# A change to a kernel

A Trainium2 kernel in Tile for eight cores. Each change is traced through the code before it is run; then its result is given, and at the end why.

## The inputs

From the reference program:

~~~python
D_MODEL = 1024
BATCH = 1
SEQ = 2048
DEPTH = 1
GRID_W = 64
CTX_LEN = 256
N_HEADS = 16
N_KV_HEADS = 4
HEAD_DIM = D_MODEL // N_HEADS
Q_GROUP = N_HEADS // N_KV_HEADS
WINDOW = 128
BLOCK = 128
ROPE_THETA = 10000.0
N_POOL_GROUPS = 4
POOL_WINDOWS = (2, 4, 8, 16)
POOL_WIDTH = D_MODEL // 2
POOL_GROUP_DIM = POOL_WIDTH // N_POOL_GROUPS
Q_WIDTH = N_HEADS * HEAD_DIM
KV_WIDTH = N_KV_HEADS * HEAD_DIM
N_BRANCHES = 2
GATE_WIDTH = N_BRANCHES * D_MODEL
IN_WIDTH = Q_WIDTH + 2 * KV_WIDTH + POOL_WIDTH + GATE_WIDTH
D_FF = 4 * D_MODEL
N_MOD = 6
ALPHA = (2.0 * DEPTH) ** 0.25
BETA = (8.0 * DEPTH) ** -0.25
LN_EPS = 1e-6
NEG_INF = -1e30
kernel_name = "hybrid_pool_swa_dit_block"
_first_inputs = setup_float32
_narrow_inputs = setup_float32
~~~

The reference program's inputs, by name, type and shape, before any split over the cores:

~~~text
x: bfloat16 [1, 2048, 1024]
c: bfloat16 [1, 1024]
ctx: bfloat16 [1, 256, 1024]
c_ctx: bfloat16 [1024]
w_ada: bfloat16 [1, 1024, 6144]
b_ada: bfloat16 [1, 6144]
w_in: bfloat16 [1, 1024, 4096]
w_attn_branch: bfloat16 [1, 1024, 1024]
w_pool: bfloat16 [1, 4, 128, 256]
pool_scale: bfloat16 [1, 1024]
attn_sink: bfloat16 [1, 16]
w_out: bfloat16 [1, 1024, 1024]
ln1_g: bfloat16 [1, 1024]
ln1_b: bfloat16 [1, 1024]
w_mlp_in: bfloat16 [1, 1024, 4096]
w_mlp_out: bfloat16 [1, 4096, 1024]
ln2_g: bfloat16 [1, 1024]
ln2_b: bfloat16 [1, 1024]
~~~

## The kernel

This version passes the check below.

~~~python
import math
import ml_dtypes
import numpy as np
import concourse.bass as bass
from concourse import mybir
F32 = mybir.dt.float32
BF = mybir.dt.bfloat16
ACT = mybir.ActivationFunctionType
OP = mybir.AluOpType
ET = mybir.EngineType
D = 1024
ALPHA = 2.0 ** 0.25
EPS = 1e-6
NC = 8
ROWS = 256
GROUPS = [list(range(NC))]
def input_shard_spec():
    return {}
def _tables():
    bf = ml_dtypes.bfloat16
    d = np.arange(128) % 64
    half, dd = d // 32, d % 32
    inv = 1.0 / (10000.0 ** ((dd % 16) / 16.0))
    sign = np.where(dd < 16, -1.0, 1.0)
    cs = np.zeros((NC, 128, 2, 512), np.float64)
    for p in range(NC):
        pos = np.clip(np.arange(512) + p * ROWS - 128, 0, 2047)
        coord = np.where(half[:, None] == 0, (pos // 64)[None], (pos % 64)[None])
        ang = coord * inv[:, None]
        cs[p, :, 0] = np.cos(ang)
        cs[p, :, 1] = np.sin(ang) * sign[:, None]
    sq = np.zeros((128, 2, 128))
    sq[:, 0] = np.eye(128)
    partner = np.where(dd < 16, np.arange(128) + 16, np.arange(128) - 16)
    sq[partner, 1, np.arange(128)] = 1.0
    j, i = np.arange(128)[:, None], np.arange(128)[None]
    mk = np.zeros((NC, 128, 2, 2, 128))
    mk[:, :, :, 0] = (j >= i)[None, :, None]
    mk[:, :, :, 1] = (j <= i)[None, :, None]
    mk[0, :, 0, 0] = 0.0
    mk[NC - 1, :, 1, 1] = 0.0
    ic = np.zeros((NC, 4, ROWS))
    t = np.arange(2048)
    for g, w in enumerate((2, 4, 8, 16)):
        cnt = np.clip(t + w // 2, 0, 2048) - np.clip(t - w // 2, 0, 2048)
        ic[:, g] = (1.0 / cnt).reshape(NC, ROWS)
    fl = np.ones((NC, 2))
    fl[0, 0] = 0.0
    fl[NC - 1, 1] = 0.0
    sel = np.zeros((8, 8, 128))
    for r in range(8):
        sel[r, r] = 1.0
    return dict(
        cs=cs.astype(bf), sq=sq.astype(bf), mk=mk.astype(bf), ic=ic.astype(bf),
        fl=fl.astype(np.float32), sel=sel.astype(bf), id16=np.eye(16, dtype=np.float32),
    )
def kernel(tc, ins, outs):
    nc = tc.nc
    out = outs[0]
    T = {k: nc.inline_tensor(v, name="tbl_" + k) for k, v in _tables().items()}
    pid = nc.sync.partition_id()
    x, ctx = ins["x"], ins["ctx"]
    xt = x[0].rearrange("(n p) d -> n p d", p=128)
    w_ada, w_in = ins["w_ada"][0], ins["w_in"][0]
    w_ab, w_pool, w_out = ins["w_attn_branch"][0], ins["w_pool"][0], ins["w_out"][0]
    w1, w2 = ins["w_mlp_in"][0], ins["w_mlp_out"][0]
    from contextlib import ExitStack
    es = ExitStack()
    with es:
        const = es.enter_context(tc.sbuf_pool(name="const", bufs=1))
        ring = es.enter_context(tc.sbuf_pool(name="ring", bufs=10))
        small = es.enter_context(tc.sbuf_pool(name="small", bufs=4))
        mid = es.enter_context(tc.sbuf_pool(name="mid", bufs=1))
        psum = es.enter_context(tc.psum_pool(name="psum", bufs=4))
        psz = es.enter_context(tc.psum_pool(name="psz", bufs=2))
        def acc(name="acc"):
            return psum.tile([128, 512], F32, name=name, tag="acc")
        cT = const.tile([128, 8, 2], BF, name="cT")
        nc.scalar.dma_start(out=cT[:, :, 0], in_=ins["c"][0].rearrange("(p j) -> p j", j=8))
        nc.scalar.dma_start(out=cT[:, :, 1], in_=ins["c_ctx"].rearrange("(p j) -> p j", j=8))
        wa_v = w_ada.rearrange("(p j) n -> p j n", j=8)
        wa1 = ring.tile([128, 8, 512], BF, name="wa1", tag="ring")
        nc.sync.dma_start(out=wa1[:, :, 0:256], in_=wa_v[:, :, bass.ds(pid * 256, 256)])
        bada1 = const.tile([2, 256], BF, name="bada1")
        b_ada = ins["b_ada"]
        nc.sync.dma_start(out=bada1[:], in_=b_ada[0:1, bass.ds(pid * 256, 256)].to_broadcast([2, 256]))
        sq = const.tile([128, 2, 128], BF, name="sq")
        nc.scalar.dma_start(out=sq[:], in_=T["sq"][:])
        ident = sq[:, 0, :]
        id16 = const.tile([16, 16], F32, name="id16")
        nc.scalar.dma_start(out=id16[:], in_=T["id16"][:])
        x_own = const.tile([128, 2, D], BF, name="x_own")
        nc.sync.dma_start(out=x_own[:], in_=x[0, bass.ds(pid * ROWS, ROWS), :].rearrange("(n p) d -> p n d", p=128))
        early_cm = tc.sbuf_pool(name="early", bufs=1)
        early = early_cm.__enter__()
        xh = early.tile([128, 2, D], BF, name="xh")
        cx = early.tile([128, 2, D], BF, name="cx")
        nc.scalar.dma_start(out=cx[:], in_=ctx[0].rearrange("(n p) d -> p n d", p=128))
        first = tc.manual_schedule(engines={ET.PE, ET.DVE, ET.Activation})
        first.__enter__()
        wz = const.tile([128, 512], BF, name="wz")
        nc.vector.memset(wz[:], 0.0)
        mhalf = const.tile([128, 1], F32, name="mhalf")
        nc.vector.memset(mhalf[:], -0.5)
        def warm(n):
            for _ in range(n):
                w_ = acc("warm")
                nc.tensor.matmul(w_[:], wz[:, 0:128], wz[:], start=True, stop=True)
        th = small.tile([128, 16], F32, name="th", bufs=1)
        nc.scalar.activation(th[:], cT[:].rearrange("p j c -> p (j c)"), ACT.Tanh, scale=0.5)
        sc = const.tile([128, 8, 2], BF, name="sc")
        thx = small.tile([128, 16], F32, name="thx", bufs=1)
        nc.vector.scalar_tensor_tensor(thx[:], th[:], 1.0, cT[:].rearrange("p j c -> p (j c)"), OP.add, OP.mult)
        nc.vector.tensor_scalar(sc[:].rearrange("p j c -> p (j c)"), thx[:], 0.5, None, OP.mult)
        m1 = const.tile([2, 256], F32, name="m1")
        warm(12)
        pm = acc("pm1")
        for j in range(8):
            nc.tensor.matmul(pm[0:2, 0:256], sc[:, j, :], wa1[:, j, 0:256], start=(j == 0), stop=(j == 7))
        m1_add = nc.vector.tensor_tensor(m1[:], pm[0:2, 0:256], bada1[:], OP.add)
        g1all = const.tile([16, 256], F32, name="g1all")
        with tc.collective(replica_groups=GROUPS, shared_outs=[g1all[:]], sems=1) as cc:
            inc = cc.remote_dma_broadcast_einops(g1all[:], m1[:], remote_sem=cc.sems[0], repeat="R p f -> S (R p) f")
            cc.wait_inc(cc.sems[0], inc, acquire=[g1all[:]])
        first_load = []
        def load(dst, src):
            d = nc.sync.dma_start(out=dst, in_=src)
            if not first_load:
                tc.add_manual_dep(d.ins, m1_add.ins.name, mybir.DependencyInfo(mybir.DependencyClass.Sync, mybir.DependencyReason.DATA), reason="after the exchange's source")
                first_load.append(d)
            else:
                tc.add_manual_dep(d.ins, first_load[0].ins.name, mybir.DependencyInfo(mybir.DependencyClass.NoSync, mybir.DependencyReason.DATA), reason="queue order")
            return d
        def load_ring(src, name):
            t = ring.tile([128, 8, 512], BF, name=name, tag="ring")
            load(t[:], src)
            return t
        def win(cols):
            return w_in.rearrange("(k p) n -> p k n", p=128)[:, :, cols]
        def load_g(i):
            return load_ring(win(slice(2048 + i * 512, 2560 + i * 512)), f"w_g{i}")
        def regroup(i, raw_q):
            t_ = ring.tile([128, 8, 512], BF, name=f"w_q{i}", tag="ring")
            for k in range(8):
                nc.vector.tensor_copy(t_[:, k, :].rearrange("p (j hh d) -> p hh j d", j=4, hh=2), raw_q[:, k, :].rearrange("p (hh j d) -> p hh j d", hh=2, j=4))
            return t_
        w_kv = load_ring(win(slice(1024, 1536)), "w_kv")
        w_g = [load_g(0)]
        load(xh[:, 0, :], xt[bass.ds((pid * 2 + 15) % 16, 1)][0])
        load(xh[:, 1, :], xt[bass.ds((pid * 2 + 2) % 16, 1)][0])
        cs = const.tile([128, 2, 512], BF, name="cs")
        load(cs[:], T["cs"][bass.ds(pid, 1)])
        w_qr = [load_ring(win(slice(0, 512)), "w_qr0")]
        w_g.append(load_g(1))
        w_qr.append(load_ring(win(slice(512, 1024)), "w_qr1"))
        mk = const.tile([128, 2, 2, 128], BF, name="mk")
        load(mk[:], T["mk"][bass.ds(pid, 1)])
        sink = const.tile([128, 16], F32, name="sink")
        sinkb = const.tile([128, 16], BF, name="sinkb")
        load(sinkb[:], ins["attn_sink"][0:1, :].to_broadcast([128, 16]))
        def ln_stats(src, eps=EPS):
            st = small.tile([128, 2, 6], F32, name="st")
            for h in range(2):
                nc.vector.bn_stats(st[:, h, :], src[:, h * 512:h * 512 + 512])
            mv = small.tile([128, 2], F32, name="mv")
            nc.vector.bn_aggr(mv[:], st[:].rearrange("p a b -> p (a b)"))
            rs = small.tile([128, 1], F32, name="rs")
            ve = small.tile([128, 1], F32, name="ve")
            nc.vector.tensor_scalar(ve[:], mv[:, 1:2], eps, None, OP.add)
            nc.gpsimd.tensor_tensor(rs[:], ve[:], mhalf[:], OP.pow)
            return mv, rs
        uT = early.tile([128, 8, 512], BF, name="uT")
        ucT = early.tile([128, 8, 256], BF, name="ucT")
        def norms(srcs):
            xns = []
            stats = [ln_stats(src) for src in srcs]
            for src, (mv, rs) in zip(srcs, stats):
                xn = early.tile([128, D], BF, name="xn", bufs=2)
                nc.vector.tensor_scalar(xn[:], src, mv[:, 0:1], rs[:], OP.subtract, OP.mult)
                xns.append(xn)
            return xns
        def transposes(xns):
            tp = psz.tile([128, 8, 256], BF, name="tp", tag="z")
            for i, xn in enumerate(xns):
                for k in range(8):
                    nc.tensor.transpose(tp[:, k, i * 128:i * 128 + 128], xn[:, k * 128:k * 128 + 128], ident)
            return tp
        def modulate(tp, dst, c):
            for k in range(8):
                s_, b_ = modc[:, c, 1, k:k + 1], modc[:, c, 0, k:k + 1]
                if k % 2:
                    nc.scalar.activation(dst(k), tp(k), ACT.Identity, bias=b_, scale=s_)
                else:
                    nc.vector.tensor_scalar(dst(k), tp(k), s_, b_, OP.mult, OP.add)
        xn_o = norms([x_own[:, i, :] for i in range(2)])
        tp_o = transposes(xn_o)
        warm(4)
        pt = acc("pt1")
        for j in range(2):
            nc.tensor.matmul(pt[:, j * 16:j * 16 + 16], g1all[:, j * 128:j * 128 + 128], id16[:], start=True, stop=True)
        modc = const.tile([128, 2, 2, 8], F32, name="modc")
        pv1 = pt[:, 0:32].rearrange("p (j s r c) -> p c s r j", j=2, s=2, r=4, c=2)
        for c in range(2):
            nc.vector.tensor_copy(modc[:, c, 0, :].rearrange("p (r j) -> p r j", j=2), pv1[:, c, 0])
            nc.vector.tensor_scalar(modc[:, c, 1, :].rearrange("p (r j) -> p r j", j=2), pv1[:, c, 1], 1.0, None, OP.add)
        modulate(lambda k: tp_o[:, k, :], lambda k: uT[:, k, 128:384], 0)
        kT = mid.tile([128, 2, 512], BF, name="kT")
        kcT = mid.tile([128, 2, 256], BF, name="kcT")
        vt = mid.tile([128, 6, 4, 66], BF, name="vt", tag="hT0")
        nc.vector.memset(vt[:, :, :, 64:65], 1.0)
        qT = mid.tile([128, 2, 2, 4, 128], BF, name="qT")
        tg = mid.tile([128, 16, ROWS], BF, name="tg", tag="hT1")
        def proj2(lhs, rhs, name):
            ps = acc(name)
            for c in range(2):
                for k in range(8):
                    nc.tensor.matmul(ps[:, c * 256:c * 256 + 256], lhs(c, k), rhs(k), start=(k == 0), stop=(k == 7))
            return ps
        def v_proj(lhs, i):
            ps = acc("pv")
            for k in range(8):
                nc.tensor.matmul(ps[:, 0:256], lhs(k), w_kv[:, k, 256:512], start=(k == 0), stop=(k == 7))
            nc.scalar.activation(vt[:, i, :, 0:64], ps[:, 0:256].rearrange("p (h d) -> p h d", h=4), ACT.Copy)
        def rope_raw(ps):
            raw = mid.tile([128, 512], BF, name="raw", bufs=3)
            nc.scalar.activation(raw[:], ps[:], ACT.Copy)
            return raw
        def rope_perm(raw):
            pp = acc("prm")
            nc.tensor.matmul(pp[:], sq[:, 1, :], raw[:], start=True, stop=True)
            return pp
        def rope_mix(raw, pp, cos, sin, split, dst, src4):
            t2 = mid.tile([128, 512], BF, name="t2", bufs=2)
            nc.vector.tensor_tensor(split(raw[:]), split(raw[:]), cos, OP.mult)
            nc.vector.tensor_tensor(split(t2[:]), split(pp[:]), sin, OP.mult)
            nc.vector.tensor_tensor(dst, src4(raw[:]), src4(t2[:]), OP.add)
        wk = lambda c, k: w_kv[:, k, c * 128:c * 128 + 128]
        csv = cs[:].rearrange("p a (s t) -> p a s t", s=4)
        def gate_pair(i):
            ps = acc("pg")
            for c2 in range(2):
                c = i * 2 + c2
                for k in range(8):
                    nc.tensor.matmul(ps[:, c2 * 256:c2 * 256 + 256], w_g[c // 4][:, k, (c % 4) * 128:(c % 4) * 128 + 128], uT[:, k, 128:384], start=(k == 0), stop=(k == 7))
            nc.scalar.activation(tg[:, i * 2:i * 2 + 2, :].rearrange("p c t -> p (c t)"), ps[:], ACT.Tanh, scale=0.5)
        two = "p (c t) -> p c t"
        ps = proj2(wk, lambda k: uT[:, k, 128:384], "pk")
        raw_ko = rope_raw(ps)
        for i in (1, 2):
            v_proj(lambda k, i=i: uT[:, k, i * 128:i * 128 + 128], i)
        xn_c = norms([cx[:, i, :] for i in range(2)])
        gate_pair(0)
        pp_ko = rope_perm(raw_ko)
        tp_c = transposes(xn_c)
        modulate(lambda k: tp_c[:, k, :], lambda k: ucT[:, k, :], 1)
        gate_pair(1)
        bc = lambda a: a.unsqueeze(1).to_broadcast([128, 2, 256])
        rope_mix(raw_ko, pp_ko, bc(cs[:, 0, 128:384]), bc(cs[:, 1, 128:384]), lambda v: v.rearrange(two, c=2), kT[:, :, 128:384], lambda v: v.rearrange(two, c=2))
        xn_h = norms([xh[:, i, :] for i in range(2)])
        ps = proj2(wk, lambda k: ucT[:, k, :], "pkc")
        nc.scalar.activation(kcT[:].rearrange("p c t -> p (c t)"), ps[:], ACT.Copy)
        for i in range(2):
            v_proj(lambda k, i=i: ucT[:, k, i * 128:i * 128 + 128], 4 + i)
        uhT = lambda k: uT[:, k, :].rearrange("p (s t) -> p s t", s=4)[:, 0::3, :]
        tp_h = transposes(xn_h)
        modulate(lambda k: tp_h[:, k, :].rearrange("p (s t) -> p s t", s=2), uhT, 0)
        w_q = [regroup(0, w_qr[0])]
        csq = cs[:, :, 128:384].unsqueeze(2).to_broadcast([128, 2, 2, 256])
        def q_proj(kp, jj):
            ps = proj2(lambda c, k: w_q[kp][:, k, (jj * 2 + c) * 128:(jj * 2 + c) * 128 + 128], lambda k: uT[:, k, 128:384], "pq")
            return rope_raw(ps)
        def q_fin(kp, jj, raw, pp):
            rope_mix(raw, pp, csq[:, 0], csq[:, 1], lambda v: v.rearrange("p (j t) -> p j t", j=2), qT[:, kp, :, jj * 2:jj * 2 + 2, :], lambda v: v.rearrange("p (j t q) -> p t j q", j=2, t=2))
        w_q_raw = []
        raw0 = q_proj(0, 0)
        raw1 = q_proj(0, 1)
        pp0 = rope_perm(raw0)
        ps = proj2(wk, uhT, "pkh")
        raw_kh = rope_raw(ps)
        q_fin(0, 0, raw0, pp0)
        pp1 = rope_perm(raw1)
        for i in (0, 3):
            v_proj(lambda k, i=i: uT[:, k, i * 128:i * 128 + 128], i)
        q_fin(0, 1, raw1, pp1)
        pp_kh = rope_perm(raw_kh)
        w_q.append(regroup(1, w_qr[1]))
        gate_pair(2)
        kv5 = "p (c s t) -> p c s t"
        bh = lambda a: a.unsqueeze(1).to_broadcast([128, 2, 2, 128])
        f5 = lambda v: v.rearrange(kv5, c=2, s=2)
        kdst = kT[:].rearrange("p c (s t) -> p c s t", s=4)[:, :, 0::3, :]
        t2h = mid.tile([128, 512], BF, name="t2", bufs=2)
        for c in range(2):
            cc_ = slice(c * 256, c * 256 + 256)
            hv = lambda v: v[:, cc_].rearrange("p (s t) -> p s t", s=2)
            nc.vector.tensor_tensor(hv(raw_kh), hv(raw_kh), csv[:, 0, 0::3, :], OP.mult)
            nc.vector.tensor_tensor(hv(t2h), hv(pp_kh), csv[:, 1, 0::3, :], OP.mult)
            nc.vector.tensor_tensor(kdst[:, c], hv(raw_kh), hv(t2h), OP.add)
        nc.vector.tensor_scalar(sink[:], sinkb[:], 80.0, None, OP.min)
        nc.scalar.activation(sink[:], sink[:], ACT.Exp)
        gate_pair(3)
        raw0 = q_proj(1, 0)
        raw1 = q_proj(1, 1)
        pp0 = rope_perm(raw0)
        q_fin(1, 0, raw0, pp0)
        first.__exit__(None, None, None)
        second = tc.manual_schedule(engines={ET.PE})
        second.__enter__()
        w_p = load_ring(win(slice(1536, 2048)), "w_p")
        wa2 = load_ring(wa_v[:, :, bass.ds(pid * 512 + 2048, 512)], "wa2")
        bada2 = const.tile([1, 512], BF, name="bada2")
        load(bada2[:], b_ada[0:1, bass.ds(pid * 512 + 2048, 512)])
        fl = const.tile([128, 2], F32, name="fl")
        load(fl[:], T["fl"][bass.ds(pid, 1)].to_broadcast([128, 2]))
        ic = const.tile([128, 4, ROWS], BF, name="ic")
        load(ic[:].rearrange("p g t -> p (g t)"), T["ic"][bass.ds(pid, 1)].rearrange("o g t -> o (g t)").to_broadcast([128, 4 * ROWS]))
        w_g.append(load_g(2))
        w_g.append(load_g(3))
        sel = const.tile([8, 8, 128], BF, name="sel")
        load(sel[:], T["sel"][:])
        w_pl = const.tile([128, 4, 256], BF, name="w_pl")
        load(w_pl[:], w_pool.rearrange("g c d -> c g d"))
        ps_col = const.tile([128, 8], BF, name="ps_col")
        load(ps_col[:], ins["pool_scale"][0].rearrange("(k p) -> p k", p=128))
        w_abt = [load_ring(w_ab.rearrange("(k p) n -> p k n", p=128)[:, :, i * 512:i * 512 + 512], f"w_ab{i}") for i in range(2)]
        w_ot = [load_ring(w_out.rearrange("(k p) n -> p k n", p=128)[:, :, i * 512:i * 512 + 512], f"w_o{i}") for i in range(2)]
        lnb = {}
        for nm in ("ln1_g", "ln1_b", "ln2_g", "ln2_b"):
            lnb[nm] = const.tile([128, D], BF, name=nm)
            load(lnb[nm][:], ins[nm][0:1, :].to_broadcast([128, D]))
        attnT = mid.tile([128, 8, ROWS], BF, name="attnT")
        ao = mid.tile([128, 2, 16, 64], BF, name="ao")
        den = mid.tile([128, 2, 16], F32, name="den")
        rec = mid.tile([128, 2, 16], F32, name="rec")
        NE = 272
        pe = mid.tile([128, 4, NE], BF, name="pe")
        s2 = mid.tile([128, 4, NE], BF, name="s2")
        s4 = mid.tile([128, 3, NE], BF, name="s4")
        pooled = mid.tile([128, 4, ROWS], BF, name="pooled")
        psf = const.tile([128, 8], F32, name="psf")
        m2 = const.tile([1, 512], F32, name="m2")
        g2all = const.tile([8, 512], F32, name="g2all")
        mod2 = const.tile([128, 2, 8], F32, name="mod2")
        g2bf = const.tile([8, 512], BF, name="g2bf")
        gb = const.tile([128, 2, D], BF, name="gb")
        def p_proj(g):
            ps = acc("pp")
            for k in range(8):
                nc.tensor.matmul(ps[:, 0:NE], w_p[:, k, g * 128:g * 128 + 128], uT[:, k, 120:120 + NE], start=(k == 0), stop=(k == 7))
            nc.vector.tensor_copy(pe[:, g, :], ps[:, 0:NE])
        def pooling():
            nc.vector.tensor_scalar(pe[:, :, 0:8], pe[:, :, 0:8], fl[:, 0:1], None, OP.mult)
            nc.vector.tensor_scalar(pe[:, :, 264:272], pe[:, :, 264:272], fl[:, 1:2], None, OP.mult)
            nc.vector.tensor_tensor(s2[:, :, 0:271], pe[:, :, 0:271], pe[:, :, 1:272], OP.add)
            nc.vector.tensor_tensor(pooled[:, 0, :], s2[:, 0, 7:263], ic[:, 0, :], OP.mult)
            nc.vector.tensor_tensor(s4[:, :, 0:269], s2[:, 1:4, 0:269], s2[:, 1:4, 2:271], OP.add)
            nc.vector.tensor_tensor(pooled[:, 1, :], s4[:, 0, 6:262], ic[:, 1, :], OP.mult)
            nc.vector.tensor_tensor(s2[:, 2:4, 0:265], s4[:, 1:3, 0:265], s4[:, 1:3, 4:269], OP.add)
            nc.vector.tensor_tensor(pooled[:, 2, :], s2[:, 2, 4:260], ic[:, 2, :], OP.mult)
            nc.vector.tensor_tensor(s4[:, 2, 0:257], s2[:, 3, 0:257], s2[:, 3, 8:265], OP.add)
            nc.vector.tensor_tensor(pooled[:, 3, :], s4[:, 2, 0:256], ic[:, 3, :], OP.mult)
            nc.vector.tensor_tensor(pooled[:], pooled[:], pe[:, :, 8:264], OP.subtract)
        def mod2_send():
            pm = acc("pm2")
            for j in range(8):
                nc.tensor.matmul(pm[0:1, :], sc[:, j, 0:1], wa2[:, j, :], start=(j == 0), stop=(j == 7))
            nc.vector.tensor_tensor(m2[:], pm[0:1, :], bada2[:], OP.add)
            with tc.collective(replica_groups=GROUPS, shared_outs=[g2all[:]], sems=1) as cc:
                inc = cc.remote_dma_broadcast_einops(g2all[:], m2[:], remote_sem=cc.sems[0], repeat="R p f -> S (R p) f")
                cc.wait_inc(cc.sems[0], inc, acquire=[g2all[:]])
        def mod2_use():
            pt = acc("pt2")
            for j in range(4):
                nc.tensor.matmul(pt[:, j * 8:j * 8 + 8], g2all[:, j * 128:j * 128 + 128], id16[0:8, 0:8], start=True, stop=True)
            pv2 = pt[:, 0:32].rearrange("p (j s r) -> p s r j", j=4, s=4, r=2)
            nc.vector.tensor_copy(mod2[:, 0, :].rearrange("p (r j) -> p r j", j=4), pv2[:, 1])
            nc.vector.tensor_scalar(mod2[:, 1, :].rearrange("p (r j) -> p r j", j=4), pv2[:, 2], 1.0, None, OP.add)
            nc.vector.tensor_copy(g2bf[:], g2all[:])
            for gi, (r0, f) in enumerate(((0, 0.5 / ALPHA), (6, 1.0 / ALPHA))):
                for h in range(2):
                    pb = acc("pb")
                    nc.tensor.matmul(pb[:], sel[:, r0 + h, :], g2bf[:], start=True, stop=True)
                    nc.vector.tensor_scalar(gb[:, gi, h * 512:h * 512 + 512], pb[:], f, None, OP.mult)
            for i in range(2):
                for k in range(8):
                    nc.vector.tensor_tensor(w_ot[i][:, k, :], w_ot[i][:, k, :], gb[:, 0, i * 512:i * 512 + 512], OP.mult)
        def pool_gate(c):
            nc.vector.tensor_scalar(tg[:, 8 + c, :], tg[:, 8 + c, :], 1.0, psf[:, c:c + 1], OP.add, OP.mult)
        def pool_out(c2):
            pl = acc("ppl")
            for c1 in range(2):
                c = c2 * 2 + c1
                nc.tensor.matmul(pl[:, c1 * 256:c1 * 256 + 256], w_pl[:, c // 2, (c % 2) * 128:(c % 2) * 128 + 128], pooled[:, c // 2, :], start=True, stop=True)
            d_ = tg[:, 8 + c2 * 2:10 + c2 * 2, :].rearrange("p c t -> p (c t)")
            nc.vector.tensor_tensor(d_, pl[:], d_, OP.mult)
        def psf_cast():
            nc.vector.tensor_copy(psf[:], ps_col[:])
        def scores(t, kp, kt):
            sps = psz.tile([128, 2, 512], F32, name="sps", tag="z")
            for b in range(2):
                sl = slice(b * 64, b * 64 + 64)
                if kt < 3:
                    kk = kT[sl, kp, (t + kt) * 128:(t + kt) * 128 + 128]
                else:
                    kk = kcT[sl, kp, (kt - 3) * 128:(kt - 3) * 128 + 128]
                nc.tensor.matmul(sps[:, b, :], kk, qT[sl, kp, t].rearrange("p j q -> p (j q)"), start=True, stop=True)
            pt_ = mid.tile([128, 2, 512], BF, name="pt_", bufs=8)
            nc.scalar.activation(pt_[:], sps[:], ACT.Exp, scale=0.125)
            if kt in (0, 2):
                mv_ = pt_[:].rearrange("p b (j q) -> p (b j) q", j=4)
                mb = mk[:, t, kt // 2, :].unsqueeze(1).to_broadcast([128, 8, 128])
                nc.vector.tensor_tensor(mv_, mv_, mb, OP.mult)
            return pt_
        def weighted(t, kp, b, pts):
            kv = kp * 2 + b
            pa = acc("pa")
            for j in range(4):
                for n, kt in enumerate(KTS):
                    vi = t + kt if kt < 3 else kt + 1
                    nc.tensor.matmul(pa[:, j * 65:j * 65 + 65], pts[kt][:, b, j * 128:j * 128 + 128], vt[:, vi, kv, 0:65], start=(n == 0), stop=(n == 4))
            pav = pa[:, 0:260].rearrange("p (j e) -> p j e", j=4)
            hs = slice(kv * 4, kv * 4 + 4)
            nc.vector.tensor_tensor(den[:, t, hs], pav[:, :, 64], sink[:, hs], OP.add)
            nc.vector.reciprocal(rec[:, t, hs], den[:, t, hs])
            nc.vector.tensor_tensor(ao[:, t, hs, :], pav[:, :, 0:64], rec[:, t, hs].unsqueeze(2).to_broadcast([128, 4, 64]), OP.mult)
        KTS = (0, 2, 1, 3, 4)
        from functools import partial
        fill = [lambda: q_fin(1, 1, raw1, rope_perm(raw1)), partial(p_proj, 0), partial(p_proj, 1), partial(p_proj, 2), partial(p_proj, 3), pooling, mod2_send, partial(gate_pair, 4), psf_cast, partial(gate_pair, 5), partial(gate_pair, 6), partial(gate_pair, 7), mod2_use]
        fill += [partial(pool_gate, c) for c in range(8)]
        fill += [partial(pool_out, c) for c in range(4)]
        pe_fill = [f for f in fill]
        def next_fill(n=1):
            for _ in range(n):
                if pe_fill:
                    pe_fill.pop(0)()
        prev = None
        for t in range(2):
            for kp in range(2):
                pts = {}
                for n, kt in enumerate(KTS):
                    pts[kt] = scores(t, kp, kt)
                    if n == 1 and prev is not None:
                        weighted(*prev[:2], 0, prev[2])
                    elif n == 2 and prev is not None:
                        weighted(*prev[:2], 1, prev[2])
                    else:
                        next_fill()
                prev = (t, kp, pts)
        next_fill(2)
        for b in range(2):
            weighted(*prev[:2], b, prev[2])
        next_fill(100)
        early_cm.__exit__(None, None, None)
        late = es.enter_context(tc.sbuf_pool(name="late", bufs=1, reuse_waits="tile"))
        mT = mid.tile([128, 8, ROWS], BF, name="mT")
        x1 = late.tile([128, 2, D], BF, name="x1")
        u2T = late.tile([128, 8, ROWS], BF, name="u2T")
        tps = {}
        def attn_t(t):
            tpa = acc_bf("tpa")
            for k in range(8):
                nc.tensor.transpose(tpa[:, k, :], ao[:, t, 2 * k:2 * k + 2, :].rearrange("p h d -> p (h d)"), ident)
            nc.scalar.activation(attnT[:, :, t * 128:t * 128 + 128], tpa[:], ACT.Copy)
        def merge(t, f):
            tcol = slice(t * 128, t * 128 + 128)
            pa = acc("pad")
            for c4 in range(4):
                for k in range(8):
                    nc.tensor.matmul(pa[:, c4 * 128:c4 * 128 + 128], w_abt[f][:, k, c4 * 128:c4 * 128 + 128], attnT[:, k, tcol], start=(k == 0), stop=(k == 7))
            ma = mid.tile([128, 4, 128], BF, name="ma", bufs=2)
            nc.vector.scalar_tensor_tensor(ma[:], tg[:, f * 4:f * 4 + 4, tcol], 1.0, pa[:].rearrange("p (c t) -> p c t", c=4), OP.add, OP.mult)
            nc.vector.tensor_tensor(mT[:, f * 4:f * 4 + 4, tcol], ma[:], tg[:, 8 + f * 4:12 + f * 4, tcol], OP.add)
        def out_proj(t):
            tcol = slice(t * 128, t * 128 + 128)
            z = psz.tile([128, 2, 512], F32, name="z1", tag="z")
            for n in range(2):
                nc.tensor.matmul(z[:, n, :], ident, x_own[:, t, n * 512:n * 512 + 512], start=True, stop=False)
                for k in range(8):
                    nc.tensor.matmul(z[:, n, :], mT[:, k, tcol], w_ot[n][:, k, :], start=False, stop=(k == 7))
            mv, rs = ln_stats(z[:].rearrange("p a b -> p (a b)"), eps=EPS / ALPHA ** 2)
            nm_ = small.tile([128, 1], F32, name="nmr")
            nc.vector.scalar_tensor_tensor(nm_[:], mv[:, 0:1], -1.0, rs[:], OP.mult, OP.mult)
            xn1 = late.tile([128, D], BF, name="xn1", bufs=2)
            nc.scalar.activation(xn1[:], z[:].rearrange("p a b -> p (a b)"), ACT.Identity, bias=nm_[:], scale=rs[:])
            nc.vector.tensor_tensor(xn1[:], xn1[:], lnb["ln1_g"][:], OP.mult)
            nc.vector.tensor_tensor(x1[:, t, :], xn1[:], lnb["ln1_b"][:], OP.add)
            mv, rs = ln_stats(x1[:, t, :])
            xn2 = late.tile([128, D], BF, name="xn2", bufs=2)
            nc.vector.tensor_scalar(xn2[:], x1[:, t, :], mv[:, 0:1], rs[:], OP.subtract, OP.mult)
            return xn2
        def acc_bf(name):
            return psum.tile([128, 8, 128], BF, name=name, tag="acc")
        def to_u2(t, xn2):
            tcol = slice(t * 128, t * 128 + 128)
            tp = acc_bf("tp2")
            for k in range(8):
                nc.tensor.transpose(tp[:, k, :], xn2[:, k * 128:k * 128 + 128], ident)
            for k in range(8):
                if k % 2:
                    nc.scalar.activation(u2T[:, k, tcol], tp[:, k, :], ACT.Identity, bias=mod2[:, 0, k:k + 1], scale=mod2[:, 1, k:k + 1])
                else:
                    nc.vector.tensor_scalar(u2T[:, k, tcol], tp[:, k, :], mod2[:, 1, k:k + 1], mod2[:, 0, k:k + 1], OP.mult, OP.add)
        attn_t(0)
        attn_t(1)
        merge(0, 0)
        merge(0, 1)
        merge(1, 0)
        xn2_0 = out_proj(0)
        merge(1, 1)
        xn2_1 = out_proj(1)
        w1t = [load_ring(w1.rearrange("(k p) n -> p k n", p=128)[:, :, i * 512:i * 512 + 512], f"w1_{i}") for i in range(8)]
        hTs = [mid.tile([128, 32, 128], BF, name=f"hT{t}", tag=f"hT{t}") for t in range(2)]
        w2v = w2.rearrange("(s k p) n -> s p k n", s=8, p=128)
        w2t = []
        for i in range(8):
            t_ = ring.tile([128, 4, 1024], BF, name=f"w2_{i}", tag="ring")
            load(t_[:], w2v[i])
            w2t.append(t_)
        def scale_w2(i):
            for k in range(4):
                nc.vector.tensor_tensor(w2t[i][:, k, :], w2t[i][:, k, :], gb[:, 1, :], OP.mult)
        def mlp_in(i, t):
            tcol = slice(t * 128, t * 128 + 128)
            ph = acc("ph")
            for c4 in range(4):
                for k in range(8):
                    nc.tensor.matmul(ph[:, c4 * 128:c4 * 128 + 128], w1t[i][:, k, c4 * 128:c4 * 128 + 128], u2T[:, k, tcol], start=(k == 0), stop=(k == 7))
            rl = late.tile([128, 512], BF, name="rl", bufs=3)
            nc.scalar.activation(rl[:], ph[:], ACT.Relu)
            v = rl[:].rearrange("p (c t) -> p c t", c=4)
            nc.vector.tensor_tensor(hTs[t][:, i * 4:i * 4 + 4, :], v, v, OP.mult)
        to_u2(0, xn2_0)
        for i in range(3):
            mlp_in(i, 0)
        to_u2(1, xn2_1)
        mlp_in(3, 0)
        for i in range(4):
            mlp_in(i, 1)
        for i in range(4, 8):
            mlp_in(i, 0)
            mlp_in(i, 1)
        for i in range(8):
            scale_w2(i)
        for t in range(2):
            z = psz.tile([128, 2, 512], F32, name="z2", tag="z")
            for n in range(2):
                nc.tensor.matmul(z[:, n, :], ident, x1[:, t, n * 512:n * 512 + 512], start=True, stop=False)
            for kf in range(32):
                for n in range(2):
                    nc.tensor.matmul(z[:, n, :], hTs[t][:, kf, :], w2t[kf // 4][:, kf % 4, n * 512:n * 512 + 512], start=False, stop=(kf == 31))
            mv, rs = ln_stats(z[:].rearrange("p a b -> p (a b)"), eps=EPS / ALPHA ** 2)
            nm_ = small.tile([128, 1], F32, name="nmr2")
            nc.vector.scalar_tensor_tensor(nm_[:], mv[:, 0:1], -1.0, rs[:], OP.mult, OP.mult)
            for h in range(2):
                hc = slice(h * 512, h * 512 + 512)
                on = late.tile([128, 512], BF, name="on", bufs=2)
                og = late.tile([128, 512], BF, name="og", bufs=4)
                nc.scalar.activation(on[:], z[:, h, :], ACT.Identity, bias=nm_[:], scale=rs[:])
                nc.vector.tensor_tensor(on[:], on[:], lnb["ln2_g"][:, hc], OP.mult)
                nc.vector.tensor_tensor(og[:], on[:], lnb["ln2_b"][:, hc], OP.add)
                ga = ring.tile([128, 8, 512], BF, name=f"ga{t}{h}", tag="ring")
                with tc.collective(replica_groups=GROUPS, shared_outs=[ga[:]], sems=1) as cc:
                    inc = cc.remote_dma_broadcast_einops(ga[:], og[:], remote_sem=cc.sems[0], repeat="R p f -> S p R f")
                    cc.wait_inc(cc.sems[0], inc, acquire=[ga[:]])
                ov = out[0].rearrange("(r t p) d -> t p r d", r=8, t=2)
                nc.sync.dma_start(out=ov[t, :, :, hc], in_=ga[:])
        second.__exit__(None, None, None)
~~~

## The check

Each version is built for the chip and then run in the instruction-level simulator with its race detector on. The run must end, and the outputs must be finite and agree with the reference within bounds. A version can fail by a data race, a semaphore race, a deadlock, NaN or inf, wrong values, a read of memory that it has not written, or a refusal by the build. The simulator fills memory that was never written with NaN and refuses most reads of bytes that still belong to an earlier tile. Tile gives a tile its slot at its first write; tiles of one tag take their slots in the order in which the code first writes them, while other ready work may be reordered; a deadlock over slots is found when the kernel is built.

## Change 1, to the kernel above

~~~diff
--- before.py
+++ after.py
@@ -3,6 +3,7 @@
 import numpy as np
 import concourse.bass as bass
 from concourse import mybir
+from concourse.libnrt import PhysicalAddress, get_dma_mask_from_physical, logical_to_physical_core_id
 F32 = mybir.dt.float32
 BF = mybir.dt.bfloat16
 ACT = mybir.ActivationFunctionType
@@ -79,6 +80,8 @@
         nc.scalar.dma_start(out=cT[:, :, 0], in_=ins["c"][0].rearrange("(p j) -> p j", j=8))
         nc.scalar.dma_start(out=cT[:, :, 1], in_=ins["c_ctx"].rearrange("(p j) -> p j", j=8))
         wa_v = w_ada.rearrange("(p j) n -> p j n", j=8)
+        x_own = const.tile([128, 2, D], BF, name="x_own")
+        nc.sync.dma_start(out=x_own[:], in_=x[0, bass.ds(pid * ROWS, ROWS), :].rearrange("(n p) d -> p n d", p=128))
         wa1 = ring.tile([128, 8, 512], BF, name="wa1", tag="ring")
         nc.sync.dma_start(out=wa1[:, :, 0:256], in_=wa_v[:, :, bass.ds(pid * 256, 256)])
         bada1 = const.tile([2, 256], BF, name="bada1")
@@ -89,23 +92,22 @@
         ident = sq[:, 0, :]
         id16 = const.tile([16, 16], F32, name="id16")
         nc.scalar.dma_start(out=id16[:], in_=T["id16"][:])
-        x_own = const.tile([128, 2, D], BF, name="x_own")
-        nc.sync.dma_start(out=x_own[:], in_=x[0, bass.ds(pid * ROWS, ROWS), :].rearrange("(n p) d -> p n d", p=128))
         early_cm = tc.sbuf_pool(name="early", bufs=1)
         early = early_cm.__enter__()
         xh = early.tile([128, 2, D], BF, name="xh")
         cx = early.tile([128, 2, D], BF, name="cx")
-        nc.scalar.dma_start(out=cx[:], in_=ctx[0].rearrange("(n p) d -> p n d", p=128))
+        w_kv = ring.tile([128, 8, 512], BF, name="w_kv", tag="ring")
+        nc.sync.dma_start(out=w_kv[:], in_=w_in.rearrange("(k p) n -> p k n", p=128)[:, :, 1024:1536])
         first = tc.manual_schedule(engines={ET.PE, ET.DVE, ET.Activation})
         first.__enter__()
-        wz = const.tile([128, 512], BF, name="wz")
+        wz = const.tile([128, 256], BF, name="wz")
         nc.vector.memset(wz[:], 0.0)
         mhalf = const.tile([128, 1], F32, name="mhalf")
         nc.vector.memset(mhalf[:], -0.5)
         def warm(n):
             for _ in range(n):
                 w_ = acc("warm")
-                nc.tensor.matmul(w_[:], wz[:, 0:128], wz[:], start=True, stop=True)
+                nc.tensor.matmul(w_[:, 0:256], wz[:, 0:128], wz[:], start=True, stop=True)
         th = small.tile([128, 16], F32, name="th", bufs=1)
         nc.scalar.activation(th[:], cT[:].rearrange("p j c -> p (j c)"), ACT.Tanh, scale=0.5)
         sc = const.tile([128, 8, 2], BF, name="sc")
@@ -113,15 +115,65 @@
         nc.vector.scalar_tensor_tensor(thx[:], th[:], 1.0, cT[:].rearrange("p j c -> p (j c)"), OP.add, OP.mult)
         nc.vector.tensor_scalar(sc[:].rearrange("p j c -> p (j c)"), thx[:], 0.5, None, OP.mult)
         m1 = const.tile([2, 256], F32, name="m1")
-        warm(12)
-        pm = acc("pm1")
-        for j in range(8):
-            nc.tensor.matmul(pm[0:2, 0:256], sc[:, j, :], wa1[:, j, 0:256], start=(j == 0), stop=(j == 7))
-        m1_add = nc.vector.tensor_tensor(m1[:], pm[0:2, 0:256], bada1[:], OP.add)
         g1all = const.tile([16, 256], F32, name="g1all")
-        with tc.collective(replica_groups=GROUPS, shared_outs=[g1all[:]], sems=1) as cc:
-            inc = cc.remote_dma_broadcast_einops(g1all[:], m1[:], remote_sem=cc.sems[0], repeat="R p f -> S (R p) f")
-            cc.wait_inc(cc.sems[0], inc, acquire=[g1all[:]])
+        def mod1_send():
+            pm = acc("pm1")
+            for j in range(8):
+                nc.tensor.matmul(pm[0:2, 0:256], sc[:, j, :], wa1[:, j, 0:256], start=(j == 0), stop=(j == 7))
+            add = nc.vector.tensor_tensor(m1[:], pm[0:2, 0:256], bada1[:], OP.add)
+            with tc.collective(replica_groups=GROUPS, shared_outs=[g1all[:]], sems=1) as cc:
+                inc = cc.remote_dma_broadcast_einops(g1all[:], m1[:], remote_sem=cc.sems[0], repeat="R p f -> S (R p) f")
+                cc.wait_inc(cc.sems[0], inc, acquire=[g1all[:]])
+            return add
+        def ln_stats(src, eps=EPS, on_act=False):
+            mv = small.tile([128, 2], F32, name="mv")
+            ve = small.tile([128, 1], F32, name="ve")
+            if on_act:
+                jk = ucT[:, 0:4, :].rearrange("p k t -> p (k t)")
+                sm = small.tile([128, 2], F32, name="sm", bufs=1)
+                m_2 = small.tile([128, 1], F32, name="m_2", bufs=1)
+                nc.scalar.activation(jk, src, ACT.Copy, accum_out=sm[:, 0:1])
+                nc.scalar.activation(jk, src, ACT.Square, scale=1.0 / 32.0, accum_out=sm[:, 1:2])
+                nc.vector.tensor_scalar(mv[:, 0:1], sm[:, 0:1], 1.0 / D, None, OP.mult)
+                nc.vector.tensor_tensor(m_2[:], mv[:, 0:1], mv[:, 0:1], OP.mult)
+                nc.vector.scalar_tensor_tensor(ve[:], sm[:, 1:2], eps, m_2[:], OP.add, OP.subtract)
+            else:
+                st = small.tile([128, 2, 6], F32, name="st")
+                for h in range(2):
+                    nc.vector.bn_stats(st[:, h, :], src[:, h * 512:h * 512 + 512])
+                nc.vector.bn_aggr(mv[:], st[:].rearrange("p a b -> p (a b)"))
+                nc.vector.tensor_scalar(ve[:], mv[:, 1:2], eps, None, OP.add)
+            rs = small.tile([128, 1], F32, name="rs")
+            nc.gpsimd.tensor_tensor(rs[:], ve[:], mhalf[:], OP.pow)
+            return mv, rs
+        uT = early.tile([128, 8, 512], BF, name="uT")
+        ucT = early.tile([128, 8, 256], BF, name="ucT")
+        def normalize(src, st):
+            xn = early.tile([128, D], BF, name="xn", bufs=2)
+            nc.vector.tensor_scalar(xn[:], src, st[0][:, 0:1], st[1][:], OP.subtract, OP.mult)
+            return xn
+        def norms(srcs):
+            stats = [ln_stats(src) for src in srcs]
+            return [normalize(src, st) for src, st in zip(srcs, stats)]
+        def transposes(xns):
+            tp = psz.tile([128, 8, 256], BF, name="tp", tag="z")
+            for i, xn in enumerate(xns):
+                for k in range(8):
+                    nc.tensor.transpose(tp[:, k, i * 128:i * 128 + 128], xn[:, k * 128:k * 128 + 128], ident)
+            return tp
+        def modulate(tp, dst, c):
+            for k in range(8):
+                s_, b_ = modc[:, c, 1, k:k + 1], modc[:, c, 0, k:k + 1]
+                if k in (1, 4, 7):
+                    nc.scalar.activation(dst(k), tp(k), ACT.Identity, bias=b_, scale=s_)
+                else:
+                    nc.vector.tensor_scalar(dst(k), tp(k), s_, b_, OP.mult, OP.add)
+        warm(32)
+        st0 = ln_stats(x_own[:, 0, :])
+        st1 = ln_stats(x_own[:, 1, :], on_act=True)
+        xn_o = [normalize(x_own[:, 0, :], st0)]
+        m1_add = mod1_send()
+        xn_o.append(normalize(x_own[:, 1, :], st1))
         first_load = []
         def load(dst, src):
             d = nc.sync.dma_start(out=dst, in_=src)
@@ -144,13 +196,13 @@
             for k in range(8):
                 nc.vector.tensor_copy(t_[:, k, :].rearrange("p (j hh d) -> p hh j d", j=4, hh=2), raw_q[:, k, :].rearrange("p (hh j d) -> p hh j d", hh=2, j=4))
             return t_
-        w_kv = load_ring(win(slice(1024, 1536)), "w_kv")
+        load(cx[:], ctx[0].rearrange("(n p) d -> p n d", p=128))
         w_g = [load_g(0)]
+        w_qr = [load_ring(win(slice(0, 512)), "w_qr0")]
         load(xh[:, 0, :], xt[bass.ds((pid * 2 + 15) % 16, 1)][0])
         load(xh[:, 1, :], xt[bass.ds((pid * 2 + 2) % 16, 1)][0])
         cs = const.tile([128, 2, 512], BF, name="cs")
         load(cs[:], T["cs"][bass.ds(pid, 1)])
-        w_qr = [load_ring(win(slice(0, 512)), "w_qr0")]
         w_g.append(load_g(1))
         w_qr.append(load_ring(win(slice(512, 1024)), "w_qr1"))
         mk = const.tile([128, 2, 2, 128], BF, name="mk")
@@ -158,43 +210,8 @@
         sink = const.tile([128, 16], F32, name="sink")
         sinkb = const.tile([128, 16], BF, name="sinkb")
         load(sinkb[:], ins["attn_sink"][0:1, :].to_broadcast([128, 16]))
-        def ln_stats(src, eps=EPS):
-            st = small.tile([128, 2, 6], F32, name="st")
-            for h in range(2):
-                nc.vector.bn_stats(st[:, h, :], src[:, h * 512:h * 512 + 512])
-            mv = small.tile([128, 2], F32, name="mv")
-            nc.vector.bn_aggr(mv[:], st[:].rearrange("p a b -> p (a b)"))
-            rs = small.tile([128, 1], F32, name="rs")
-            ve = small.tile([128, 1], F32, name="ve")
-            nc.vector.tensor_scalar(ve[:], mv[:, 1:2], eps, None, OP.add)
-            nc.gpsimd.tensor_tensor(rs[:], ve[:], mhalf[:], OP.pow)
-            return mv, rs
-        uT = early.tile([128, 8, 512], BF, name="uT")
-        ucT = early.tile([128, 8, 256], BF, name="ucT")
-        def norms(srcs):
-            xns = []
-            stats = [ln_stats(src) for src in srcs]
-            for src, (mv, rs) in zip(srcs, stats):
-                xn = early.tile([128, D], BF, name="xn", bufs=2)
-                nc.vector.tensor_scalar(xn[:], src, mv[:, 0:1], rs[:], OP.subtract, OP.mult)
-                xns.append(xn)
-            return xns
-        def transposes(xns):
-            tp = psz.tile([128, 8, 256], BF, name="tp", tag="z")
-            for i, xn in enumerate(xns):
-                for k in range(8):
-                    nc.tensor.transpose(tp[:, k, i * 128:i * 128 + 128], xn[:, k * 128:k * 128 + 128], ident)
-            return tp
-        def modulate(tp, dst, c):
-            for k in range(8):
-                s_, b_ = modc[:, c, 1, k:k + 1], modc[:, c, 0, k:k + 1]
-                if k % 2:
-                    nc.scalar.activation(dst(k), tp(k), ACT.Identity, bias=b_, scale=s_)
-                else:
-                    nc.vector.tensor_scalar(dst(k), tp(k), s_, b_, OP.mult, OP.add)
-        xn_o = norms([x_own[:, i, :] for i in range(2)])
         tp_o = transposes(xn_o)
-        warm(4)
+        warm(3)
         pt = acc("pt1")
         for j in range(2):
             nc.tensor.matmul(pt[:, j * 16:j * 16 + 16], g1all[:, j * 128:j * 128 + 128], id16[:], start=True, stop=True)
@@ -246,48 +263,43 @@
         two = "p (c t) -> p c t"
         ps = proj2(wk, lambda k: uT[:, k, 128:384], "pk")
         raw_ko = rope_raw(ps)
+        xn_c = norms([cx[:, i, :] for i in range(2)])
         for i in (1, 2):
             v_proj(lambda k, i=i: uT[:, k, i * 128:i * 128 + 128], i)
-        xn_c = norms([cx[:, i, :] for i in range(2)])
         gate_pair(0)
-        pp_ko = rope_perm(raw_ko)
         tp_c = transposes(xn_c)
         modulate(lambda k: tp_c[:, k, :], lambda k: ucT[:, k, :], 1)
+        pp_ko = rope_perm(raw_ko)
         gate_pair(1)
+        w_q = [regroup(0, w_qr[0])]
+        ps = proj2(wk, lambda k: ucT[:, k, :], "pkc")
+        nc.scalar.activation(kcT[:].rearrange("p c t -> p (c t)"), ps[:], ACT.Copy)
+        xn_h = norms([xh[:, i, :] for i in range(2)])
+        for i in range(2):
+            v_proj(lambda k, i=i: ucT[:, k, i * 128:i * 128 + 128], 4 + i)
         bc = lambda a: a.unsqueeze(1).to_broadcast([128, 2, 256])
         rope_mix(raw_ko, pp_ko, bc(cs[:, 0, 128:384]), bc(cs[:, 1, 128:384]), lambda v: v.rearrange(two, c=2), kT[:, :, 128:384], lambda v: v.rearrange(two, c=2))
-        xn_h = norms([xh[:, i, :] for i in range(2)])
-        ps = proj2(wk, lambda k: ucT[:, k, :], "pkc")
-        nc.scalar.activation(kcT[:].rearrange("p c t -> p (c t)"), ps[:], ACT.Copy)
-        for i in range(2):
-            v_proj(lambda k, i=i: ucT[:, k, i * 128:i * 128 + 128], 4 + i)
         uhT = lambda k: uT[:, k, :].rearrange("p (s t) -> p s t", s=4)[:, 0::3, :]
-        tp_h = transposes(xn_h)
-        modulate(lambda k: tp_h[:, k, :].rearrange("p (s t) -> p s t", s=2), uhT, 0)
-        w_q = [regroup(0, w_qr[0])]
         csq = cs[:, :, 128:384].unsqueeze(2).to_broadcast([128, 2, 2, 256])
         def q_proj(kp, jj):
             ps = proj2(lambda c, k: w_q[kp][:, k, (jj * 2 + c) * 128:(jj * 2 + c) * 128 + 128], lambda k: uT[:, k, 128:384], "pq")
             return rope_raw(ps)
         def q_fin(kp, jj, raw, pp):
             rope_mix(raw, pp, csq[:, 0], csq[:, 1], lambda v: v.rearrange("p (j t) -> p j t", j=2), qT[:, kp, :, jj * 2:jj * 2 + 2, :], lambda v: v.rearrange("p (j t q) -> p t j q", j=2, t=2))
-        w_q_raw = []
         raw0 = q_proj(0, 0)
+        tp_h = transposes(xn_h)
+        modulate(lambda k: tp_h[:, k, :].rearrange("p (s t) -> p s t", s=2), uhT, 0)
         raw1 = q_proj(0, 1)
         pp0 = rope_perm(raw0)
+        q_fin(0, 0, raw0, pp0)
         ps = proj2(wk, uhT, "pkh")
         raw_kh = rope_raw(ps)
-        q_fin(0, 0, raw0, pp0)
         pp1 = rope_perm(raw1)
+        q_fin(0, 1, raw1, pp1)
+        w_q.append(regroup(1, w_qr[1]))
         for i in (0, 3):
             v_proj(lambda k, i=i: uT[:, k, i * 128:i * 128 + 128], i)
-        q_fin(0, 1, raw1, pp1)
         pp_kh = rope_perm(raw_kh)
-        w_q.append(regroup(1, w_qr[1]))
-        gate_pair(2)
-        kv5 = "p (c s t) -> p c s t"
-        bh = lambda a: a.unsqueeze(1).to_broadcast([128, 2, 2, 128])
-        f5 = lambda v: v.rearrange(kv5, c=2, s=2)
         kdst = kT[:].rearrange("p c (s t) -> p c s t", s=4)[:, :, 0::3, :]
         t2h = mid.tile([128, 512], BF, name="t2", bufs=2)
         for c in range(2):
@@ -296,9 +308,9 @@
             nc.vector.tensor_tensor(hv(raw_kh), hv(raw_kh), csv[:, 0, 0::3, :], OP.mult)
             nc.vector.tensor_tensor(hv(t2h), hv(pp_kh), csv[:, 1, 0::3, :], OP.mult)
             nc.vector.tensor_tensor(kdst[:, c], hv(raw_kh), hv(t2h), OP.add)
+        gate_pair(2)
         nc.vector.tensor_scalar(sink[:], sinkb[:], 80.0, None, OP.min)
         nc.scalar.activation(sink[:], sink[:], ACT.Exp)
-        gate_pair(3)
         raw0 = q_proj(1, 0)
         raw1 = q_proj(1, 1)
         pp0 = rope_perm(raw0)
@@ -425,10 +437,18 @@
             nc.vector.tensor_tensor(ao[:, t, hs, :], pav[:, :, 0:64], rec[:, t, hs].unsqueeze(2).to_broadcast([128, 4, 64]), OP.mult)
         KTS = (0, 2, 1, 3, 4)
         from functools import partial
-        fill = [lambda: q_fin(1, 1, raw1, rope_perm(raw1)), partial(p_proj, 0), partial(p_proj, 1), partial(p_proj, 2), partial(p_proj, 3), pooling, mod2_send, partial(gate_pair, 4), psf_cast, partial(gate_pair, 5), partial(gate_pair, 6), partial(gate_pair, 7), mod2_use]
-        fill += [partial(pool_gate, c) for c in range(8)]
-        fill += [partial(pool_out, c) for c in range(4)]
-        pe_fill = [f for f in fill]
+        def p_last():
+            p_proj(3)
+            pooling()
+        def pool_gates():
+            psf_cast()
+            for c in range(8):
+                pool_gate(c)
+        def gates_mod2():
+            mod2_use()
+            gate_pair(7)
+        pe_fill = [lambda: q_fin(1, 1, raw1, rope_perm(raw1)), mod2_send, partial(p_proj, 0), partial(p_proj, 1), partial(p_proj, 2), p_last, partial(gate_pair, 3), partial(gate_pair, 4), partial(gate_pair, 5), mod2_use, partial(gate_pair, 6), partial(gate_pair, 7), pool_gates]
+        pe_fill += [partial(pool_out, c) for c in range(4)]
         def next_fill(n=1):
             for _ in range(n):
                 if pe_fill:
@@ -501,11 +521,11 @@
                 else:
                     nc.vector.tensor_scalar(u2T[:, k, tcol], tp[:, k, :], mod2[:, 1, k:k + 1], mod2[:, 0, k:k + 1], OP.mult, OP.add)
         attn_t(0)
-        attn_t(1)
         merge(0, 0)
         merge(0, 1)
+        attn_t(1)
+        xn2_0 = out_proj(0)
         merge(1, 0)
-        xn2_0 = out_proj(0)
         merge(1, 1)
         xn2_1 = out_proj(1)
         w1t = [load_ring(w1.rearrange("(k p) n -> p k n", p=128)[:, :, i * 512:i * 512 + 512], f"w1_{i}") for i in range(8)]
@@ -541,27 +561,52 @@
             mlp_in(i, 1)
         for i in range(8):
             scale_w2(i)
+        def to_rank0(pieces, stores):
+            with tc.collective(replica_groups=GROUPS, shared_outs=[ga[:] for ga, _ in pieces], sems=1, alternate_barrier_sems=True) as cc:
+                for arm in tc.SwitchCoreId([ET.Pool, ET.SP]):
+                    r = arm.logical % NC
+                    base = arm.logical - r
+                    phys = [logical_to_physical_core_id(base + i, arm.node_id_4) for i in range(NC)]
+                    masks = [get_dma_mask_from_physical(p, phys[0]) for p in phys]
+                    dst = PhysicalAddress.from_phys(phys[0])
+                    for ga, og in pieces:
+                        cc.remote_dma(ga[:, r, :], og[:], remote_sem=cc.sems[0], pid=dst.pnc, routing_id=arm.pa.rid, dma_engine_mask=masks[r])
+                    if r == 0:
+                        cc.wait_inc(cc.sems[0], len(pieces) * sum(m.bit_count() for m in masks), acquire=[ga[:] for ga, _ in pieces])
+                        for (ga, _), dst_ in zip(pieces, stores):
+                            nc.sync.dma_start(out=dst_, in_=ga[:])
+        ov = out[0].rearrange("(r t p) d -> t p r d", r=8, t=2)
         for t in range(2):
             z = psz.tile([128, 2, 512], F32, name="z2", tag="z")
+            st = small.tile([128, 2, 6], F32, name="st2")
             for n in range(2):
                 nc.tensor.matmul(z[:, n, :], ident, x1[:, t, n * 512:n * 512 + 512], start=True, stop=False)
-            for kf in range(32):
-                for n in range(2):
+                for kf in range(32):
                     nc.tensor.matmul(z[:, n, :], hTs[t][:, kf, :], w2t[kf // 4][:, kf % 4, n * 512:n * 512 + 512], start=False, stop=(kf == 31))
-            mv, rs = ln_stats(z[:].rearrange("p a b -> p (a b)"), eps=EPS / ALPHA ** 2)
+                nc.vector.bn_stats(st[:, n, :], z[:, n, :])
+            mv = small.tile([128, 2], F32, name="mv2")
+            nc.vector.bn_aggr(mv[:], st[:].rearrange("p a b -> p (a b)"))
+            ve = small.tile([128, 1], F32, name="ve2")
+            rs = small.tile([128, 1], F32, name="rs2")
+            nc.vector.tensor_scalar(ve[:], mv[:, 1:2], EPS / ALPHA ** 2, None, OP.add)
+            nc.gpsimd.tensor_tensor(rs[:], ve[:], mhalf[:], OP.pow)
             nm_ = small.tile([128, 1], F32, name="nmr2")
             nc.vector.scalar_tensor_tensor(nm_[:], mv[:, 0:1], -1.0, rs[:], OP.mult, OP.mult)
+            pieces = []
             for h in range(2):
                 hc = slice(h * 512, h * 512 + 512)
                 on = late.tile([128, 512], BF, name="on", bufs=2)
                 og = late.tile([128, 512], BF, name="og", bufs=4)
-                nc.scalar.activation(on[:], z[:, h, :], ACT.Identity, bias=nm_[:], scale=rs[:])
+                if h:
+                    nc.vector.tensor_scalar(on[:], z[:, h, :], mv[:, 0:1], rs[:], OP.subtract, OP.mult)
+                else:
+                    nc.scalar.activation(on[:], z[:, h, :], ACT.Identity, bias=nm_[:], scale=rs[:])
                 nc.vector.tensor_tensor(on[:], on[:], lnb["ln2_g"][:, hc], OP.mult)
                 nc.vector.tensor_tensor(og[:], on[:], lnb["ln2_b"][:, hc], OP.add)
                 ga = ring.tile([128, 8, 512], BF, name=f"ga{t}{h}", tag="ring")
-                with tc.collective(replica_groups=GROUPS, shared_outs=[ga[:]], sems=1) as cc:
-                    inc = cc.remote_dma_broadcast_einops(ga[:], og[:], remote_sem=cc.sems[0], repeat="R p f -> S p R f")
-                    cc.wait_inc(cc.sems[0], inc, acquire=[ga[:]])
-                ov = out[0].rearrange("(r t p) d -> t p r d", r=8, t=2)
-                nc.sync.dma_start(out=ov[t, :, :, hc], in_=ga[:])
+                pieces.append((ga, og))
+                if t == 1:
+                    to_rank0(pieces[h:], [ov[t, :, :, hc]])
+            if t == 0:
+                to_rank0(pieces, [ov[t, :, :, 0:512], ov[t, :, :, 512:1024]])
         second.__exit__(None, None, None)
~~~

### Trace

1. Hunks in diff order.
 - An import of `PhysicalAddress` and mask helpers.
 - `x_own` loads before `wa1`. `w_kv` (tag ring) loads early on sync. `cx` moves to `load`.
 - `wz` shrinks to 256 columns, and `warm` writes `w_[:, 0:256]`.
 - `mod1_send` becomes a function. `ln_stats` gains an ACT path that uses `ucT` as scratch. `modulate` uses ACT for k in (1, 4, 7).
 - Load order becomes cx, g0, qr0, xh, cs, g1, qr1.
 - The first phase is reordered (acc, z, raw, t2, xn tags), and `gate_pair(3)` leaves it.
 - The fill list is reordered. `attn_t(1)` and `out_proj(0)` move.
 - In the tail, n becomes the outer loop, `bn_stats` runs per bank, and `to_rank0` replaces the four broadcasts.

2. Does the ACT statistics path read anything unwritten? `jk = ucT[:, 0:4, :]` is 4*256 = 1024 columns, equal to `src`. `ucT` is bound before the first call. `Copy` writes `jk` with `accum_out=sm[:, 0:1]`, and `Square` rewrites it with `sm[:, 1:2]`. Both are ACT writes to SBUF, and `jk` is never read. The next writers of `ucT` are the ctx `modulate` calls, an ordinary tracked write-after-write.

3. Are the values right? `scale=1/32` makes each square x²/1024, so the second sum is E[x²]. The first sum times 1/D is the mean. `(sum + eps) - m_2` is the variance plus eps. `sm` and `m_2` are fp32. The Trainium skill gives ACTIVATE an accumulator output that adds fp32 results along the free dimension. This agrees with `bn_aggr` up to rounding.

4. Can `mod1_send` wait on something behind it? DVE order is: memsets, `thx`, `sc`, statistics for rows 0 and 1, xn 0, the `m1` add, xn 1. ACT order is Tanh, Copy, Square. PE runs 32 warms and then pm1. The warms rotate over four acc slots with no reader, and all are PE writes. Nothing here needs `g1all`. `load(cx)` waits on `m1_add`, and `norms(cx)` comes later on DVE. No cycle.

5. Ring slots. First writes are wa1, w_kv, g0, qr0, g1, qr1, w_q0, w_q1, w_p, wa2, which fill 10. Then g2 takes wa1's, and g3, ab0, ab1, o0 and o1 follow as other slots are freed. Does o0 deadlock now that `gate_pair(3)`, the last reader of g1, is a fill? The fill order is `mod2_send`, p_proj 0 to 2, `p_last`, gates 3, 4, 5, `mod2_use`. `mod2_use` is the first consumer of `w_ot`, and gate 3 stands before it on PE. Gate 4 needs g2, whose slot came from wa1. It closes.

6. Later ring: w1_4 to w1_7 follow g2, g3, ab0, ab1. w2_0 and w2_1 follow o0 and o1, and w2_2 to w2_7 follow w1_0 to w1_5. ga00 and ga01 take w1_6 and w1_7; ga10 and ga11 take w2_0 and w2_1. The last read of w2_0 is at t=1, n=1, before the final statistics, hence before `og` of t=1. No cycle.

7. PSUM and raw slots in the reordered phase. `prm` for ko is held until `rope_mix(raw_ko, ...)`. After it come pg1, pkc, pv, and the next pv may need its slot. On DVE the ko mix stands behind ctx modulate, regroup 0 and the xh norms. These need earlier PE work and loads, and the norms also GpSimd's `pow`. Raw has three buffers: ko, q00, q01, then kh reuses ko, already mixed. Tag z: tp_h follows tp_o, already modulated. xn: xn_c needs tp_o's transposes and xn_h needs tp_c's, both earlier on PE. It closes.

8. Are halo columns read too soon? `pkh` and `v_proj` for 0 and 3 come after `modulate(... uhT, 0)`. The q projections before it read only 128:384. Closed.

9. Fill data: `pooling` follows p_proj 3 inside `p_last`; `pool_gates` calls `psf_cast` first and stands after gates 4 to 7, which write tg 8 to 15; `pool_out` is last. `gates_mod2` is unused. `next_fill(100)` drains the list. `out_proj(0)` reads mT columns 0:128, written by `merge(0,0)` and `merge(0,1)`.

10. Space in bytes, with SBUF padded to 32. Ring is 81920. Mid is 67680. Const is 35804 plus about 68 padding, with wz at 512. Late is 25600, larger than early's 24576. Small: th and thx 128; st and st2 512; mv, rs, ve, nmr, nmr2, mv2, ve2, rs2 at 128 each = 1024; sm and m_2 64; total 1728. Sum: 212800. The Trainium skill's usable space is about 208 KiB. It fits, but barely; the smaller `wz` pays for much of the new small tiles.

11. Tail accumulation. For n=0, start, then kf 0 to 31, with stop at 31, all in bank 0 of z. `bn_stats` on bank 0 then overlaps PE on bank 1. The Trainium skill says different banks may be accessed at once. Later ACT reads bank 0 and DVE bank 1, again disjoint. Each DVE operation has one PSUM tensor input. `on` for h=1 is (z-mean)*rs, equal to the ACT form. Closed.

12. `to_rank0`: each rank r writes `ga[:, r, :]` at rank 0, shape [128, 512], from `og`. Do contributions overlap? r differs per rank, so no. At t=0 there are two pieces, and the wait is 2 times the sum of eight mask bit counts; at t=1 it is one piece per call. Each DMA carries `masks[r]`, so the expected total matches if each engine in a mask adds one. The rank 0 arm waits, with `acquire`, before the store in the same arm. Senders are indexed with `phys[0]` as target, consistently on both sides.

13. Can a late write or a semaphore of one call satisfy another? Other ranks do not wait for data, so they may run ahead into the next call. `alternate_barrier_sems=True` separates neighbouring entry barriers, and the third call cannot pass until every rank has entered the second. `og` has four buffers for four tiles, so no source is overwritten. Whether `cc.sems` is distinct per call is decided in builder lines not printed.

14. Only rank 0 stores: `ov[t, :, :, hc]` for t 0 and 1 and both halves covers 8*2*128 rows by 1024 columns. Whether other cores' output is examined is not printed. This and step 13 are the open risk.

15. Weighing: slots, banks, values and space close. The riskiest new access is the peers' write into rank 0's `ga`, closed by the collective's entry barrier and by `cc.wait_inc(..., acquire=...)` before the store. A pass is expected, with some doubt over the one-sided collective.

Verdict before the run: it passes the check (chance of passing: 71 in 100).

### Result

The version passed the check.

## Why change 1 passed

A near version read memory that it had not written, or went out of bounds:

~~~text
concourse.bass_interp.WorkerFailure: Worker process crashed during simulation: 7 (exit code 1)
Worker 7 raised RuntimeError: Attempt to read data for sbuf tensor ga00_2304 (id: 205) accessed memory that's potentially conflicting with
- w1_6_1557 (line 187, id: 170)
~~~

From that version to this one:

~~~diff
--- before.py
+++ after.py
@@ -562,7 +562,7 @@
         for i in range(8):
             scale_w2(i)
-        def to_rank0(pieces):
-            with tc.collective(replica_groups=GROUPS, shared_outs=[ga[:] for ga, _ in pieces], sems=1) as cc:
-                for arm in tc.SwitchCoreId([ET.Pool]):
+        def to_rank0(pieces, stores):
+            with tc.collective(replica_groups=GROUPS, shared_outs=[ga[:] for ga, _ in pieces], sems=1, alternate_barrier_sems=True) as cc:
+                for arm in tc.SwitchCoreId([ET.Pool, ET.SP]):
                     r = arm.logical % NC
                     base = arm.logical - r
@@ -574,4 +574,6 @@
                     if r == 0:
                         cc.wait_inc(cc.sems[0], len(pieces) * sum(m.bit_count() for m in masks), acquire=[ga[:] for ga, _ in pieces])
+                        for (ga, _), dst_ in zip(pieces, stores):
+                            nc.sync.dma_start(out=dst_, in_=ga[:])
         ov = out[0].rearrange("(r t p) d -> t p r d", r=8, t=2)
         for t in range(2):
@@ -605,9 +607,6 @@
                 pieces.append((ga, og))
                 if t == 1:
-                    to_rank0(pieces[h:])
+                    to_rank0(pieces[h:], [ov[t, :, :, hc]])
             if t == 0:
-                to_rank0(pieces)
-            for h in range(2):
-                eng = nc.scalar if (t, h) == (1, 1) else nc.sync
-                eng.dma_start(out=ov[t, :, :, h * 512:h * 512 + 512], in_=pieces[h][0][:])
+                to_rank0(pieces, [ov[t, :, :, 0:512], ov[t, :, :, 512:1024]])
         second.__exit__(None, None, None)
~~~

In `to_rank0` the data of every rank goes to one core: each arm sends to `phys[0]`, so only rank 0's `ga` tiles are filled. On the other seven cores the slot is never written as `ga`. The place that could most easily have broken is therefore the read of `ga`. It stands under `if r == 0`, after `cc.wait_inc(..., acquire=...)`. That call holds no engine; the store, reading an acquired buffer in the same arm, waits for the arm's count. Naming `ET.SP` in `tc.SwitchCoreId([ET.Pool, ET.SP])` fits a store issued on `nc.sync` inside the arm.

The near version stored from `pieces[h][0]` after the join, on every core. Its message is from worker 7, a core that receives nothing: the read of `ga00` met `w1_6`, the earlier tile of that ring slot. Counting the ring's first writes gives the same pair: 10 slots, `ga00` after `w1_6`. Moving the stores into the arm removes that read.

The deciding rule comes from the check's statement and the message: the simulator refuses most reads of bytes that still belong to an earlier tile, and the near version's store made such a read. The part played by `alternate_barrier_sems=True` alone is not run.

On a chip. No chip run of this version is shown, and a pass in the simulator leaves that open.

The trace in hindsight. The forecast was right. Step 14 decides it with "Only rank 0 stores", but it counts output coverage and lists this as an "open risk"; it never says that the other seven cores' `ga` tiles stay unwritten, which is what the near version tripped on. Step 12 is false in "The rank 0 arm waits": `cc.wait_inc` executes nothing there, and the store is what waits for the count. Step 6's pair of ga00 with w1_6 and step 10's sum (212800 bytes) recount correctly. Step 12's "if each engine in a mask adds one" and step 13's barrier reasoning and per-call `cc.sems` rest on unprinted builder lines. The pass shows that neither led to a fault in the simulator, not that the barrier reasoning is right, since `alternate_barrier_sems=True` was not varied alone; it does settle step 14's doubt about output on other cores.

To carry over. When a broadcast is replaced by a gather to one core, check that every read of the receiving tile runs only on the core that receives, inside that core's arm and on a buffer named in `acquire=`; on the other cores the slot still holds an earlier tile.
